# Weight streaming for the MoE experts: whole-matrix loads in the expert loop, a rotated ring of weight slots, and a new feature-to-partition layout

A Trainium2 kernel in raw Bass, reviewed for correctness before it was run.

## The reference

~~~python
import jax, jax.numpy as jnp
from jax import lax
import numpy as np
D_MODEL = 1024
BATCH = 1
SEQ = 256
DEPTH = 1
DEC_BATCH = 8
DEC_SEQ = 4
PAST_LEN = 2048
PAGE_SIZE = 128
D_RNN = D_MODEL
N_GATE_BLOCKS = 8
GATE_BLOCK = D_RNN // N_GATE_BLOCKS
CONV_A_WIDTH = 4
RG_C = 8.0
D_CONF = D_MODEL
CONF_WIDTH = 31
N_EXPERTS = 32
TOP_K = 4
D_EXPERT = D_MODEL
SWIGLU_LIMIT = 7.0
SWIGLU_ALPHA = 1.702
EPS = 1e-6
D_IN = D_RNN + 2 * D_CONF + 2 * D_MODEL
kernel_name = 'hawk_conformer_moe_parallel_step'
def rmsnorm(x, g):
    x32 = x.astype(jnp.float32)
    y = x32 * lax.rsqrt(jnp.mean(x32 * x32, axis=-1, keepdims=True) + EPS)
    return (y * g.astype(jnp.float32)).astype(x.dtype)
def layernorm(x, g, b):
    x32 = x.astype(jnp.float32)
    mu = jnp.mean(x32, axis=-1, keepdims=True)
    xc = x32 - mu
    y = xc * lax.rsqrt(jnp.mean(xc * xc, axis=-1, keepdims=True) + EPS)
    return (y * g.astype(jnp.float32) + b.astype(jnp.float32)).astype(x.dtype)
def causal_dwconv(x, buf, w, b):
    k = w.shape[0]
    xcat = jnp.concatenate([buf.astype(x.dtype), x], axis=1)
    y = lax.conv_general_dilated(xcat, w[:, None, :].astype(x.dtype), window_strides=(1,),
                                 padding='VALID', dimension_numbers=('NWC', 'WIO', 'NWC'),
                                 feature_group_count=x.shape[-1])
    return y + b, xcat[:, xcat.shape[1] - (k - 1):]
def block_diag(x, w, b):
    bsz, t, _ = x.shape
    xb = x.reshape(bsz, t, N_GATE_BLOCKS, GATE_BLOCK)
    y = jnp.einsum('btnc,ncd->btnd', xb, w)
    return y.reshape(bsz, t, D_RNN) + b
def rglru(x, h0, w_a, b_a, w_x, b_x, lam):
    r = jax.nn.sigmoid(block_diag(x, w_a, b_a).astype(jnp.float32))
    i = jax.nn.sigmoid(block_diag(x, w_x, b_x).astype(jnp.float32))
    log_a = -RG_C * r * jax.nn.softplus(-lam.astype(jnp.float32))
    a = jnp.exp(log_a)
    u = jnp.sqrt(-jnp.expm1(2.0 * log_a)) * (i * x.astype(jnp.float32))
    def step(h, au):
        a_t, u_t = au
        h = a_t * h + u_t
        return h, h
    h_last, hs = lax.scan(step, h0.astype(jnp.float32),
                          (jnp.swapaxes(a, 0, 1), jnp.swapaxes(u, 0, 1)))
    return jnp.swapaxes(hs, 0, 1).astype(x.dtype), h_last
def moe(x, w_router, b_router, w_gate, b_gate, w_up, b_up, w_down, b_down):
    bsz, t, d = x.shape
    xf = x.reshape(-1, d)
    logits = (xf @ w_router).astype(jnp.float32) + b_router.astype(jnp.float32)
    vals, idx = lax.top_k(logits, TOP_K)
    probs = jax.nn.softmax(vals, axis=-1)
    combine = jnp.einsum('nk,nke->ne', probs, jax.nn.one_hot(idx, N_EXPERTS, dtype=jnp.float32))
    out = jnp.zeros((xf.shape[0], d), jnp.float32)
    for e in range(N_EXPERTS):
        g = jnp.minimum(xf @ w_gate[e] + b_gate[e], SWIGLU_LIMIT)
        u = jnp.clip(xf @ w_up[e] + b_up[e], -SWIGLU_LIMIT, SWIGLU_LIMIT)
        hdn = (u + 1.0) * (g * jax.nn.sigmoid(SWIGLU_ALPHA * g))
        out = out + combine[:, e:e + 1] * (hdn @ w_down[e] + b_down[e]).astype(jnp.float32)
    return out.astype(x.dtype).reshape(bsz, t, d)
def layer(x, conv_a_buf, h0, conf_buf, g_mix, w_in, w_conv_a, b_conv_a, w_rg_a, b_rg_a,
          w_rg_x, b_rg_x, rg_lambda, w_conf_dw, b_conf_dw, g_conf_ln, b_conf_ln, w_conf_pw,
          b_conf_pw, w_out, g_ffn, w_router, b_router, w_gate, b_gate, w_up, b_up, w_down, b_down):
    hn = rmsnorm(x, g_mix)
    z = hn @ w_in
    o1 = D_RNN
    o2 = o1 + 2 * D_CONF
    o3 = o2 + D_MODEL
    xa, u_glu, gate_a, gate_b = z[..., :o1], z[..., o1:o2], z[..., o2:o3], z[..., o3:]
    xa_c, new_conv_a = causal_dwconv(xa, conv_a_buf, w_conv_a, b_conv_a)
    y_a, h_last = rglru(xa_c, h0, w_rg_a, b_rg_a, w_rg_x, b_rg_x, rg_lambda)
    v = u_glu[..., :D_CONF] * jax.nn.sigmoid(u_glu[..., D_CONF:])
    v_c, new_conf = causal_dwconv(v, conf_buf, w_conf_dw, b_conf_dw)
    y_b = jax.nn.silu(layernorm(v_c, g_conf_ln, b_conf_ln)) @ w_conf_pw + b_conf_pw
    m = jax.nn.sigmoid(gate_a) * y_a + jax.nn.sigmoid(gate_b) * y_b
    h = x + m @ w_out
    y = h + moe(rmsnorm(h, g_ffn), w_router, b_router, w_gate, b_gate, w_up, b_up, w_down, b_down)
    return y, new_conv_a, h_last, new_conf
def setup_inputs(seed: int = 0) -> dict:
    key = jax.random.key(seed)
    ks = jax.random.split(key, 40)
    f32 = jnp.float32
    nrm = lambda k, shape, s: jax.random.normal(k, shape, f32) * s
    L = DEPTH
    lam_u = jax.random.uniform(ks[10], (L, D_RNN), f32, minval=0.9, maxval=0.999)
    lam_s = lam_u ** (1.0 / RG_C)
    return {
        'x_prompt': nrm(ks[0], (BATCH, SEQ, D_MODEL), 1.0),
        'x_sample': nrm(ks[1], (DEC_BATCH, DEC_SEQ, D_MODEL), 1.0),
        'state_conv_a': nrm(ks[2], (L, DEC_BATCH, CONV_A_WIDTH - 1, D_RNN), 1.0),
        'state_h': nrm(ks[3], (L, DEC_BATCH, D_RNN), 0.5),
        'state_conf': nrm(ks[4], (L, DEC_BATCH, CONF_WIDTH - 1, D_CONF), 0.5),
        'g_mix': 1.0 + nrm(ks[5], (L, D_MODEL), 0.02),
        'w_in': nrm(ks[6], (L, D_MODEL, D_IN), D_MODEL ** -0.5),
        'w_conv_a': nrm(ks[7], (L, CONV_A_WIDTH, D_RNN), CONV_A_WIDTH ** -0.5),
        'b_conv_a': nrm(ks[8], (L, D_RNN), 0.02),
        'w_rg_a': nrm(ks[9], (L, N_GATE_BLOCKS, GATE_BLOCK, GATE_BLOCK), GATE_BLOCK ** -0.5),
        'b_rg_a': nrm(ks[11], (L, D_RNN), 0.02),
        'w_rg_x': nrm(ks[12], (L, N_GATE_BLOCKS, GATE_BLOCK, GATE_BLOCK), GATE_BLOCK ** -0.5),
        'b_rg_x': nrm(ks[13], (L, D_RNN), 0.02),
        'rg_lambda': jnp.log(lam_s) - jnp.log1p(-lam_s),
        'w_conf_dw': nrm(ks[14], (L, CONF_WIDTH, D_CONF), CONF_WIDTH ** -0.5),
        'b_conf_dw': nrm(ks[15], (L, D_CONF), 0.02),
        'g_conf_ln': 1.0 + nrm(ks[16], (L, D_CONF), 0.02),
        'b_conf_ln': nrm(ks[17], (L, D_CONF), 0.02),
        'w_conf_pw': nrm(ks[18], (L, D_CONF, D_MODEL), D_CONF ** -0.5),
        'b_conf_pw': nrm(ks[19], (L, D_MODEL), 0.02),
        'w_out': nrm(ks[20], (L, D_MODEL, D_MODEL), D_MODEL ** -0.5),
        'g_ffn': 1.0 + nrm(ks[21], (L, D_MODEL), 0.02),
        'w_router': nrm(ks[22], (L, D_MODEL, N_EXPERTS), D_MODEL ** -0.5),
        'b_router': nrm(ks[23], (L, N_EXPERTS), 0.01),
        'w_gate': nrm(ks[24], (L, N_EXPERTS, D_MODEL, D_EXPERT), D_MODEL ** -0.5),
        'b_gate': nrm(ks[25], (L, N_EXPERTS, D_EXPERT), 0.02),
        'w_up': nrm(ks[26], (L, N_EXPERTS, D_MODEL, D_EXPERT), D_MODEL ** -0.5),
        'b_up': nrm(ks[27], (L, N_EXPERTS, D_EXPERT), 0.02),
        'w_down': nrm(ks[28], (L, N_EXPERTS, D_EXPERT, D_MODEL), D_EXPERT ** -0.5),
        'b_down': nrm(ks[29], (L, N_EXPERTS, D_MODEL), 0.02),
        'g_final': 1.0 + nrm(ks[30], (D_MODEL,), 0.02),
    }
def reference(x_prompt, x_sample, state_conv_a, state_h, state_conf, g_mix, w_in, w_conv_a,
              b_conv_a, w_rg_a, b_rg_a, w_rg_x, b_rg_x, rg_lambda, w_conf_dw, b_conf_dw,
              g_conf_ln, b_conf_ln, w_conf_pw, b_conf_pw, w_out, g_ffn, w_router, b_router,
              w_gate, b_gate, w_up, b_up, w_down, b_down, g_final):
    layer_params = (g_mix, w_in, w_conv_a, b_conv_a, w_rg_a, b_rg_a, w_rg_x, b_rg_x, rg_lambda,
                    w_conf_dw, b_conf_dw, g_conf_ln, b_conf_ln, w_conf_pw, b_conf_pw, w_out,
                    g_ffn, w_router, b_router, w_gate, b_gate, w_up, b_up, w_down, b_down)
    bp = x_prompt.shape[0]
    hp, hs = x_prompt, x_sample
    p_conv_a, p_h, p_conf, s_conv_a, s_h, s_conf = [], [], [], [], [], []
    for l in range(DEPTH):
        lp = [p[l] for p in layer_params]
        hp, ca, hh, cf = layer(hp,
                               jnp.zeros((bp, CONV_A_WIDTH - 1, D_RNN), hp.dtype),
                               jnp.zeros((bp, D_RNN), jnp.float32),
                               jnp.zeros((bp, CONF_WIDTH - 1, D_CONF), hp.dtype),
                               *lp)
        p_conv_a.append(ca)
        p_h.append(hh)
        p_conf.append(cf)
        hs, ca, hh, cf = layer(hs, state_conv_a[l], state_h[l], state_conf[l], *lp)
        s_conv_a.append(ca)
        s_h.append(hh)
        s_conf.append(cf)
    y_prompt = rmsnorm(hp, g_final)
    y_sample = rmsnorm(hs, g_final)
    return (y_prompt, y_sample, jnp.stack(p_conv_a), jnp.stack(p_h), jnp.stack(p_conf),
            jnp.stack(s_conv_a), jnp.stack(s_h), jnp.stack(s_conf))
_drawn_inputs = setup_inputs
def setup_inputs(seed=0):
    import zlib
    import numpy as np
    out = dict(_drawn_inputs(seed))
    spreads = {}
    factors = {'b_rg_a': 12.833,
     'b_conf_ln': 3.131,
     'b_router': 3.109,
     'b_gate': 6.605,
     'b_up': 8.0,
     'b_down': 6.285,
     'g_final': 21.28,
     'b_rg_x': 5.056}
    for name, (base, spread) in spreads.items():
        noise = np.random.default_rng([zlib.crc32(name.encode()), seed]).standard_normal(out[name].shape)
        drawn = base * np.exp(spread * noise) if base else spread * noise
        out[name] = __import__('jax').numpy.asarray(drawn.astype(out[name].dtype))
    for name, factor in factors.items():
        out[name] = (out[name] * factor).astype(out[name].dtype)
    return out
~~~

## The kernel before

This version passed the check below.

Parts that the change does not touch are left out, as marked.

~~~python
from contextlib import ExitStack
import numpy as np
import concourse.bass as bass
from concourse import mybir
from concourse.alu_op_type import AluOpType as ALU
ACT = mybir.ActivationFunctionType
F32 = mybir.dt.float32
BF16 = mybir.dt.bfloat16
I32 = mybir.dt.int32
AX_X = mybir.AxisListType.X
P = 128
D = 1024
NT = D // P
T_P = 256
SEQS, STEPS = 8, 4
T_S = SEQS * STEPS
T = T_P + T_S
TILES = 3
T_PAD = TILES * P
KA, KC = 4, 31
HA, HC = KA - 1, KC - 1
E = 32
CAP = 64
EPS = 1e-6
RG_C = 8.0
LIMIT, ALPHA = 7.0, 1.702
W_DW, W_CA, B_CA, B_RA, B_RX, LAM, B_DW, G_LN, B_LN, B_PW = 0, 31, 35, 36, 37, 38, 39, 40, 41, 42
N_PAR = 43
SLOTS = 6
KQ = NT // 2
SLOT = 4096
MIX_CHUNKS = 14
EARLY = 8
TILE_ORDER = (2, 0, 1)
BK_GU, BK_D, BK_X, BK_SEL, BK_HT, BK_OUT = 0, 2, 3, 4, 5, 6
BANKS = 7
OUT_BANKS = (BK_OUT, BK_GU, BK_SEL)
# ... lines 38 to 61 left out
JOBS = mixer_jobs()
JOB = {name: j for j, (name, _) in enumerate(JOBS)}
def emptied_before(j, who):
    return sum(w == who for _, w in JOBS[:j + 1])
def build(nc, A, O):
    with ExitStack() as ctx:
        def sb(name, shape, dt=F32):
            return ctx.enter_context(nc.sbuf_tensor(name, shape, dt))
        def sem(name):
            return ctx.enter_context(nc.semaphore(name))
# ... lines 72 to 100 left out
        WS = 21504
# ... lines 102 to 107 left out
        TW = NT * T
        XA_W, VX_W = HA + T_P + SEQS * (HA + STEPS), HC + T_P + SEQS * (HC + STEPS)
# ... lines 110 to 139 left out
        R_VS, R_XP = HC, HC + T_S
        R_XS = R_XP + HA
        N_NEW = R_XS + SEQS * HA
# ... lines 143 to 172 left out
        ps = ctx.enter_context(nc.psum_tensor("ps", [P, 8, 512], F32))
# ... lines 174 to 262 left out
        s_sum = sem("output_complete")
        s_fin = sem("final_rows_ready")
        s_end = sem("results_stored")
        def flat(ap):
            n = len(ap.shape)
            return ap if n == 2 else ap.rearrange({3: "a b c -> (a b) c", 4: "a b c d -> (a b c) d"}[n])
        w_in = A["w_in"][0].rearrange("(p k) n -> p k n", k=NT)
        w_pw = A["w_conf_pw"][0].rearrange("(k p) n -> p k n", p=P)
        w_out = A["w_out"][0].rearrange("(k p) n -> p k n", p=P)
        w_gate = A["w_gate"][0].rearrange("e (q p k) n -> e q p (k n)", q=2, k=KQ)
        w_up = A["w_up"][0].rearrange("e (q p k) n -> e q p (k n)", q=2, k=KQ)
        w_down = A["w_down"][0].rearrange("e (q p k) n -> e q p (k n)", q=2, k=KQ)
        HALF = SLOT // 2
        def cols(t):
            return slice(t // KQ * 512 + t % KQ, (t // KQ + 1) * 512, KQ)
        def slot_half(n, h):
            return ring[:, n % SLOTS, h * HALF:(h + 1) * HALF]
        def w_in_cols(n, h):
            if n < 4:
                return D + h * D + n * 256
            return [0, 0, 3 * D, 3 * D, 4 * D, 4 * D][n - 4] + (n % 2) * 512 + h * 256
        def later(e, n):
            return 2 if type(e) is not int or e > n else 0
        def gu_chunk(e, q):
            return 6 * e - 3 + q - later(e, EARLY + 1)
        def d_chunk(e, q):
            return 6 * e + 7 + q - later(e, EARLY) - (4 if type(e) is int and e == E - 1 else 0)
        N_CHUNKS = d_chunk(E - 1, 1) + 1
        def mix_landed(n):
            return 32 * (n // SLOTS + 1) - (16 if n % SLOTS == 0 else 0)
        def slot_of(m):
            return (MIX_CHUNKS + m) % SLOTS
        def landed_by(m0, e=0):
            n = MIX_CHUNKS + m0
            in_mixer = (MIX_CHUNKS - 1 - n % SLOTS) // SLOTS + 1
            held = 16 if n % SLOTS == 0 else 0
            apart = 16 if type(m0) is int and m0 >= N_CHUNKS and slot_of(m0) in (slot_of(N_CHUNKS - 2), slot_of(N_CHUNKS - 1)) else 0
            return 32 * in_mixer + 16 * (n // SLOTS + 1 - in_mixer) + 16 * e - held - apart
        LAST_FILL = ["vb1", "vb3", "vb5", "vb7", "xa3", "xa7", "ga3", "ga7", "gb3", "gb7", "pw7", "pw7", "out10", "out11"]
        EA = lambda name: emptied_before(JOB[name], "a")
        EV = lambda name: emptied_before(JOB[name], "v")
        CONV_MID = 2 * (KC // 2) + 4
        N_STORES, N_ST = 16 * 3, 16 * (SEQS + 3)
        N_CONV, N_XC = NT * (KC + 2), 2 * NT * KA
        def longest(eng):
            eng.wait_ge(s_cnt, 1)
            return eng.value_load(counts[0:1, E:E + 1], min_val=0, max_val=T)
        def more_pieces(eng, most, piece, before=None, after=None):
            with eng.If(most > CAP):
                done = eng.alloc_register("pieces_done")
                eng.reg_mov(done, 0)
                with eng.Fori(1, -(-T // CAP)) as r:
                    if before is not None:
                        before(r)
                    with eng.Fori(0, E) as e:
                        count = eng.value_load(counts[0:1, bass.ds(e, 1)], min_val=0, max_val=T)
                        with eng.If(count > r * CAP):
                            piece(e, eng.snap(done), r)
                            eng.reg_add(done, done, 1)
                if after is not None:
                    after()
        with nc.Block() as block:
            @block.sync
            def _(sp):
                for i in range(2):
                    sp.dma_start(acc[:, i, :], A["x_prompt"][0, i * P:(i + 1) * P, :]).then_inc(s_x[i], 16)
                for n in range(MIX_CHUNKS):
                    if n == 2:
                        sp.dma_start(sta_rows[0:SEQS * HA, :], flat(A["state_conv_a"][0])).then_inc(s_sta, 16)
                        sp.dma_start(sta_rows[SEQS * HA:SEQS * KA, :], A["state_h"][0]).then_inc(s_sta, 16)
                        sp.dma_start(stc_rows[0:SEQS * HC // 2],
                                     flat(A["state_conf"][0]).rearrange("(h p) d -> p h d", h=2)).then_inc(s_stc, 16)
                    if n == 4:
                        for m, name in enumerate(("w_rg_a", "w_rg_x")):
                            sp.dma_start(w_rg[:, m], A[name][0].rearrange("n c d -> c n d")).then_inc(s_wrg, 16)
                        sp.dma_start(w_rt[:].rearrange("p (q k) e -> p q k e", q=2),
                                     A["w_router"][0].rearrange("(q p k) e -> p q k e", q=2, k=KQ)).then_inc(s_rt, 16)
                        sp.dma_start(b_rt[:], A["b_router"].to_broadcast([P, E])).then_inc(s_rt, 16)
                        sp.dma_start(g_ffn[:].rearrange("p (q k) -> p q k", q=2),
                                     A["g_ffn"][0].rearrange("(q p k) -> p q k", q=2, k=KQ)).then_inc(s_rt, 16)
                    if n >= SLOTS:
                        sp.wait_ge(filled, JOB[LAST_FILL[n - SLOTS]] + 1)
                    for h in range(2):
                        if n < 10:
                            c = w_in_cols(n, h)
                            dst = slot_half(n, h).rearrange("p (k n) -> p k n", k=NT)
                            sp.dma_start(dst, w_in[:, :, c:c + 256]).then_inc(s_va if n + h == 0 else landed[n % SLOTS], 16)
                        elif n < 12:
                            k = 4 * (n - 10) + 2 * h
                            dst = slot_half(n, h).rearrange("p (k n) -> p k n", k=2)
                            sp.dma_start(dst, w_pw[:, k:k + 2, :]).then_inc(landed[n % SLOTS], 16)
                        else:
                            dst = slot_half(n, h).rearrange("p (k n) -> p k n", k=4)
                            cols = slice((n - 12) * 512, (n - 11) * 512)
                            sp.dma_start(dst, w_out[:, 4 * h:4 * h + 4, cols]).then_inc(landed[n % SLOTS], 16)
                def load(e, m, slot, kind, q):
                    if type(m) is int and m < SLOTS:
                        sp.wait_ge(filled, JOB[LAST_FILL[MIX_CHUNKS - SLOTS + m]] + 1)
                    else:
                        sp.wait_ge(used, m - SLOTS + 1)
                    src = (w_gate, w_up)[q // 2][e, q % 2] if kind == "gu" else w_down[e, q]
                    sp.dma_start(ring[:, slot, :], src).then_inc(landed[slot], 16)
                def load_gu(e, q):
                    m = q - 1 if e == 0 else gu_chunk(e, q)
                    load(e, m, slot_of(m), "gu", q)
                load_gu(0, 1)
                sp.wait_ge(empt_a, EA("st1"))
                sp.dma_start(flat(O[4][0]), st_rows[0:HC, :]).then_inc(s_st, 16)
                for s in range(SEQS):
                    sp.dma_start(O[7][0][s, HC - STEPS:, :], st_rows[R_VS + s * STEPS:R_VS + (s + 1) * STEPS, :]).then_inc(s_st, 16)
                sp.dma_start(flat(O[2][0]), st_rows[R_XP:R_XS, :]).then_inc(s_st, 16)
                sp.dma_start(flat(O[5][0]), st_rows[R_XS:N_NEW, :]).then_inc(s_st, 16)
                sp.wait_ge(filled, JOB["i7"] + 1)
                for k in range(2):
                    sp.dma_start(early_down[k], w_down[EARLY, k // KQ, :, k % KQ * D:(k % KQ + 1) * D]).then_inc(s_early, 16)
                load_gu(0, 2)
                load_gu(0, 3)
                load_gu(1, 0)
                sp.wait_ge(filled, JOB["ho1"] + 1)
                sp.wait_ge(s_m, NT)
                for h in range(2):
                    sp.dma_start(first_gu[:, h * HALF:(h + 1) * HALF], w_gate[0, 0, :, h * HALF:(h + 1) * HALF]).then_inc(s_first, 16)
                load_gu(1, 1)
                sp.wait_ge(filled, JOB["out11"] + 1)
                load_gu(1, 2)
                def load_early(k):
                    sp.dma_start(early_down[k], w_down[EARLY, k // KQ, :, k % KQ * D:(k % KQ + 1) * D]).then_inc(s_early, 16)
                sp.wait_ge(s_st, N_ST)
                load_early(3)
                sp.wait_ge(filled, JOB["logits1"] + 1)
                load_early(2)
                sp.wait_ge(s_split, 3 * TILES)
                for h in range(2):
                    sp.dma_start(spare[:, h * HALF:(h + 1) * HALF],
                                 w_down[EARLY, 1, :, h * HALF:(h + 1) * HALF]).then_inc(s_early, 16)
                load_gu(1, 3)
                for q in range(2):
                    load(0, d_chunk(0, q), slot_of(d_chunk(0, q)), "d", q)
                most = longest(sp)
                for e in range(2, EARLY + 2):
                    for q in range(4):
                        load_gu(e, q)
                    for q in range(2 if e - 1 != EARLY else 0):
                        load(e - 1, d_chunk(e - 1, q), slot_of(d_chunk(e - 1, q)), "d", q)
                with sp.Fori(EARLY + 2, E) as e:
                    for q in range(4):
                        load(e, gu_chunk(e, q), slot_of(gu_chunk(EARLY + 2, q)), "gu", q)
                    for q in range(2):
                        load(e - 1, d_chunk(e - 1, q), slot_of(d_chunk(EARLY + 1, q)), "d", q)
                w_last = A["w_down"][0][E - 1].rearrange("(q p k) n -> q p k n", q=2, k=KQ)
                for c in range(2):
                    m = d_chunk(E - 1, c)
                    sp.wait_ge(used, m - SLOTS + 1)
                    for q in range(2):
                        here = (s_right, s_last)[q] if c else s_left
                        sp.dma_start(slot_half(MIX_CHUNKS + m, q).rearrange("p (k n) -> p k n", k=KQ),
                                     w_last[q, :, :, c * 512:(c + 1) * 512]).then_inc(here, 16)
                def load_piece(e, n, r):
                    for q in range(6):
                        load(e, N_CHUNKS + 6 * n + q, slot_of(N_CHUNKS + q), "gu" if q < 4 else "d", q % 4)
                more_pieces(sp, most, load_piece, after=lambda: sp.wait_ge(s_fin, 2 * TILES))
                for i in range(TILES):
                    sp.wait_ge(s_fin, i + 1)
                    dst = O[0][0, i * P:(i + 1) * P, :] if i < 2 else flat(O[1])
                    sp.dma_start(dst, h_tok[0:min(P, T - i * P), i, :]).then_inc(s_end, 16)
                sp.wait_ge(s_end, 48)
            @block.gpsimd
            def _(pool):
# ... lines 431 to 434 left out
                pool.wait_ge(s_seed, 1)
                pool.affine_select(out=ident[:], in_=ident[:], compare_op=ALU.not_equal, fill=1.0, base=0,
                                   pattern=[[-1, P]], channel_multiplier=1).then_inc(s_const, 1)
                pool.wait_ge(s_seed, 2)
                pool.affine_select(out=tri[:], in_=tri[:], compare_op=ALU.is_gt, fill=0.0, base=0,
                                   pattern=[[1, P]], channel_multiplier=-1).then_inc(s_const, 1)
                pool.iota(slot_no[:], [[1, CAP]], base=0, channel_multiplier=0,
# ... lines 442 to 536 left out
            def _(act):
# ... lines 538 to 541 left out
                def empty(name):
                    act.wait_ge(filled, JOB[name] + 1)
                    return bank(JOB[name])
                def square(i, dst, sums):
                    act.activation(dst, acc[:, i, :], ACT.Square, accum_out=stat[:, sums + i:sums + i + 1]).then_inc(s_sq, 1)
                def root(i, n, means):
                    act.wait_ge(s_ms, n)
# ... lines 549 to 654 left out
                def turned(k, b):
                    act.wait_ge(s_htp, k + 1)
                    act.copy(hid_t[:, b], ps[:, BK_HT, :].rearrange("p (k q s) -> p k q s", k=KQ, q=2)).then_inc(s_hts, 1)
                def sigmoid(k):
                    act.wait_ge(s_gc, k + 1)
# ... lines 660 to 665 left out
                def output(k, d, last_chunk, bk=BK_D):
                    if type(k) is int and k == EARLY:
                        act.wait_ge(s_dearly, 1)
                    else:
                        act.wait_ge(used, last_chunk + 1)
                    for h in range(2):
                        ins = act.copy(y_e[d * CAP:(d + 1) * CAP, h * 512:(h + 1) * 512], ps[h * CAP:(h + 1) * CAP, bk, :])
# ... lines 673 to 696 left out
                def last_output(c, halves, done):
                    act.wait_ge(used, d_chunk(E - 1, c) + 1)
                    for h in halves:
                        ins = act.copy(y_e[CAP:2 * CAP, c * 512 + h * 256:c * 512 + (h + 1) * 256],
# ... lines 701 to 739 left out
            def _(pe):
                def fill(name):
                    j = JOB[name]
                    if j >= BANKS:
# ... lines 744 to 747 left out
                    return bank(j)
                def turn(dst, src):
                    k = src.shape[0]
                    return nc.tensor.transpose(dst, src, ident[0:k, 0:k])
# ... lines 752 to 766 left out
                for k in range(BANKS, NT):
                    fill(f"hn{k}")
                    for i in range(TILES):
                        turn_x(k, i)
                def w_in_job(name, n, h, i):
                    w = slot_half(n, h).rearrange("p (k n) -> p k n", k=NT)
                    z = fill(name)
                    for k in range(NT):
                        if name == "va0":
# ... lines 776 to 779 left out
                def turn_params():
                    pe.wait_ge(s_par, 160)
                    z = fill("par")
                    for c in range(NT):
                        ins = turn(z[:, c * N_PAR:(c + 1) * N_PAR], par_rows[0:N_PAR, c * P:(c + 1) * P])
                    ins.then_inc(filled, 1)
                def turn_states():
                    pe.wait_ge(s_sta, 32)
                    z = fill("sta")
                    for c in range(NT):
                        ins = turn(z[:, c * 32:(c + 1) * 32], sta_rows[0:32, c * P:(c + 1) * P])
                    ins.then_inc(filled, 1)
                    pe.wait_ge(s_stc, 16)
                    rows = SEQS * HC // 2
                    for i in range(4):
                        z = fill(f"stc{i}")
                        for c in range(2):
                            for h in range(2):
                                src = stc_rows[0:rows, h, (2 * i + c) * P:(2 * i + c + 1) * P]
                                ins = turn(z[:, (2 * c + h) * rows:(2 * c + h + 1) * rows], src)
                        ins.then_inc(filled, 1)
                for n in range(4):
                    pe.wait_ge(*((landed[n % SLOTS], mix_landed(n)) if n else (s_va, 16)))
                    for i in range(2):
                        w_in_job(f"va{2 * n + i}", n, 0, i)
                        if n + i == 0:
                            pe.wait_ge(landed[0], mix_landed(0))
                        w_in_job(f"vb{2 * n + i}", n, 1, i)
                        if n + i == 0:
                            turn_params()
                    if n == 0:
                        turn_states()
                def w_in_block(name, n0, tiles=range(NT)):
                    for c in tiles:
                        n = n0 + c // 4
                        pe.wait_ge(landed[n % SLOTS], mix_landed(n))
                        w_in_job(f"{name}{c}", n, c % 4 // 2, c % 2)
                w_in_block("xa", 4)
                w_in_block("ga", 6, range(4))
                w_in_block("ga", 6, range(4, NT))
                w_in_block("gb", 8, (0, 1))
                pe.wait_ge(s_vsum, NT - 1)
                nc.tensor.matmul(fill("mean")[:, 0:T], ones[:], v_sum, start=True, stop=True).then_inc(filled, 1)
                w_in_block("gb", 8, (2, 3, 4))
                z = fill("var")
                pe.wait_ge(s_vsq, NT - 1)
                nc.tensor.matmul(z[:, 0:T], ones[:], v_sq[0], start=True, stop=True).then_inc(filled, 1)
                def turn_new_states():
                    pe.wait_ge(s_new, 4)
                    for h in range(2):
                        z = fill(f"st{h}")
                        for c in range(4):
                            ins = turn(z[0:N_NEW, c * P:(c + 1) * P], new_cols[:, 4 * h + c, :])
                        ins.then_inc(filled, 1)
                pe.wait_ge(s_wrg, 32)
                for c in range(NT):
                    if c == 3:
                        w_in_block("gb", 8, (5,))
                        turn_new_states()
                    pe.wait_ge(s_xc, 4 * KA * (c // 2 + 1))
                    for m, name in enumerate(("r", "i")):
                        z = fill(f"{name}{c}")
                        nc.tensor.matmul(z[:, 0:T], w_rg[:, m, c, :], xc[:, c, :], start=True, stop=True).then_inc(filled, 1)
                w_in_block("gb", 8, (6, 7))
                for n in (10, 11):
                    pe.wait_ge(landed[n % SLOTS], mix_landed(n))
                pe.wait_ge(s_s, NT)
                w4 = [slot_half(10 + k // 4, k % 4 // 2).rearrange("p (k n) -> p k n", k=2)[:, k % 2] for k in range(NT)]
                for c in range(NT):
                    z = fill(f"pw{c}")
                    for k in range(NT):
                        ins = nc.tensor.matmul(z[:, 0:T], w4[k][:, c * P:(c + 1) * P], vc[:, k, :],
                                               start=(k == 0), stop=(k == NT - 1))
                    ins.then_inc(filled, 1)
                pe.wait_ge(s_hs, 1)
                for h in range(2):
                    z = fill(f"ho{h}")
                    for c in range(4):
                        ins = turn(z[0:1 + SEQS, c * P:(c + 1) * P], xc[:, 4 * h + c, T_P - 1::STEPS])
                    ins.then_inc(filled, 1)
                for n in (12, 13):
                    pe.wait_ge(landed[n % SLOTS], mix_landed(n))
                def w_out_cols(k, h):
                    return slot_half(12 + h, k // 4).rearrange("p (k n) -> p k n", k=4)[:, k % 4]
                pe.wait_ge(s_m, NT)
                def out_rows(i, halves=(0, 1)):
                    for h in halves:
                        z = fill(f"out{i}{h}")
                        for k in range(NT):
                            ins = nc.tensor.matmul(z[:, :], mt[:, k, i * P:(i + 1) * P], w_out_cols(k, h),
                                                   start=(k == 0), stop=(k == NT - 1))
                        ins.then_inc(filled, 1)
                def turn_h(i):
                    pe.wait_ge(s_hn, TILE_ORDER.index(i) + 1)
                    for h in range(2):
                        z = fill(f"ht{i}{'ab'[h]}")
                        for k in range(4):
                            ins = turn(z[:, k * P:(k + 1) * P], h_tok[:, i, cols(4 * h + k)])
                        ins.then_inc(filled, 1)
                def logits(i):
                    pe.wait_ge(s_rt, 48)
                    z = fill(f"logits{i}")
                    for k in range(NT):
                        if k % 4 == 0:
                            pe.wait_ge(empt_v, EV(f"ht{i}{'ab'[k // 4]}"))
                        ins = nc.tensor.matmul(z[:, 0:E], h_cm[:, k, i * P:(i + 1) * P], w_rt[:, k, :],
                                               start=(k == 0), stop=(k == NT - 1))
                    ins.then_inc(filled, 1)
                z = fill("out2")
                for k in range(NT):
                    for c in range(4):
# ... lines 891 to 912 left out
                def gather(k, b):
                    pe.wait_ge(s_sel, k + 1)
                    if not (type(k) is int and k == 0):
                        pe.wait_ge(s_xe, k)
                    for t in range(NT):
                        z = ps[:, BK_X, t * CAP:(t + 1) * CAP]
                        for s in range(3):
                            for i in range(2):
                                nc.tensor.matmul(z, h_split[:, s, i, cols(t)], sel[:, i, b, :],
                                                 start=(s == 0 and i == 0), stop=False)
                        ins = nc.tensor.matmul(z, h_rows[:, cols(t)], sel[:, 2, b, :], start=False, stop=True)
                    ins.then_inc(s_xg, 1)
                def gather_pair(e, half):
# ... lines 926 to 928 left out
                    for n in range(4):
                        t = 4 * half + n
                        z = ps[:, BK_X, n * 2 * CAP:(n + 1) * 2 * CAP]
                        for s in range(3):
                            for i in range(2):
                                nc.tensor.matmul(z, h_split[:, s, i, cols(t)], sel[:, i].rearrange("p b s -> p (b s)"),
                                                 start=(s == 0 and i == 0), stop=False)
                        ins = nc.tensor.matmul(z, h_rows[:, cols(t)], sel[:, 2].rearrange("p b s -> p (b s)"),
                                               start=False, stop=True)
                    ins.then_inc(s_xg, 1)
                def gate_up_bias(k, b, m, bk=BK_GU):
                    if m == 0:
                        pe.wait_ge(s_pick, k + 1)
                    if not (type(k) is int and k < 2):
                        pe.wait_ge((s_gc, s_uc)[m], k)
                    for h in range(2):
                        nc.tensor.matmul(ps[h * CAP:(h + 1) * CAP, bk + m, :], pick[:, b, 0, :],
                                         bias[:, m, h * 512:(h + 1) * 512], start=True, stop=False)
                def gate_up_rows(b, q, w, last=False, bk=BK_GU):
                    w = w.rearrange("p (k n) -> p k n", k=KQ)
                    for t in range(KQ):
                        for h in range(2):
                            ins = nc.tensor.matmul(ps[h * CAP:(h + 1) * CAP, bk + q // 2, :], x_e[:, KQ * (q % 2) + t, b, :],
                                                   w[:, t, h * 512:(h + 1) * 512], start=False, stop=(last and t == KQ - 1))
                    return ins
                def gate_up_chunk(b, q, slot, fill, bk=BK_GU, last=None):
                    pe.wait_ge(landed[slot], fill)
                    gate_up_rows(b, q, ring[:, slot, :], q % 2 == 1 if last is None else last, bk).then_inc(used, 1)
                def gate_up(k, b, slots, fills, spread=None, early_waits=None, paired=True):
                    gate_up_bias(k, b, 0)
                    pe.wait_ge(s_xe, k + (2 - b if paired else 1))
                    for q in range(4):
                        if q == 2:
                            gate_up_bias(k, b, 1)
                        gate_up_chunk(b, q, slots[q], fills[q])
                        if spread is not None and q < TILES:
                            if q == TILES - 1:
                                early_waits()
                            spread(q)
                def turn_selection(k, g):
                    pe.wait_ge(s_selw, k + 1)
                    if not (type(g) is int and g == 0):
                        pe.wait_ge(s_sts, g)
                    for i in range(TILES):
                        ins = turn(ps[:, BK_SEL, i * P:(i + 1) * P], sel_w[:, i].rearrange("p d s -> p (d s)"))
                    ins.then_inc(s_stp, 1)
                def hidden_ready(k):
                    pe.wait_ge(s_hid, k + 1)
                    if not (type(k) is int and k == 0):
                        pe.wait_ge(s_hts, k)
                def turn_hidden(k):
                    for t in range(KQ):
                        ins = turn(ps[:, BK_HT, t * P:(t + 1) * P], hid[:, t::KQ])
                    ins.then_inc(s_htp, 1)
                def down_bias(k, b, bk=BK_D):
                    pe.wait_ge(s_hts, k + 1)
                    pe.wait_ge(s_pickd, k + 1)
                    if not (type(k) is int and k == 0):
                        if bk == BK_D:
                            pe.wait_ge(s_y, k)
# ... lines 989 to 991 left out
                        nc.tensor.matmul(ps[h * CAP:(h + 1) * CAP, bk, :], pick[:, b, 1, :],
                                         bias[:, 2, h * 512:(h + 1) * 512], start=True, stop=False)
                def down_rows(b, k0, rows, bk=BK_D):
                    for k, w in enumerate(rows, k0):
                        for h in range(2):
                            ins = nc.tensor.matmul(ps[h * CAP:(h + 1) * CAP, bk, :], hid_t[:, b, k % KQ, k // KQ, :],
                                                   w[:, h * 512:(h + 1) * 512], start=False, stop=(k == NT - 1))
                    return ins
                def down_chunk(b, q, slot, fill, bk=BK_D):
                    pe.wait_ge(landed[slot], fill)
                    down_rows(b, 4 * q, [ring[:, slot, t * D:(t + 1) * D] for t in range(4)], bk).then_inc(used, 1)
                def down(k, b, slots, fills, gathered=None):
                    for q in range(2):
                        if gathered is not None:
                            gather_pair(gathered, q)
                        if q == 0:
                            down_bias(k, b)
                        down_chunk(b, q, slots[q], fills[q])
                def spread_tile(k, g, i, rows=P, bk=None):
                    if i == 0:
                        pe.wait_ge(s_y, k + 1)
                        pe.wait_ge(s_sts, g + 1)
                    if bk is None:
                        bk = BK_OUT
                        if not (type(g) is int and g == 0 and i == 0):
                            pe.wait_ge(s_add, TILES * g + i)
                    if i < 2 or rows < P:
                        for h in range(2):
                            ins = nc.tensor.matmul(ps[:, bk + h, :], sel_t[0:rows, i * P:(i + 1) * P],
                                                   y_e[0:rows, h * 512:(h + 1) * 512], start=True, stop=True)
                    else:
                        for c in range(4):
                            ins = nc.tensor.matmul(ps[c * T_S:(c + 1) * T_S, bk, 0:256], sel_t[:, 2 * P:T],
                                                   y_e[:, c * 256:(c + 1) * 256], start=True, stop=True)
                    ins.then_inc(s_sc, 1)
                def slots_from(m0, n):
                    return [slot_of(m0 + q) for q in range(n)]
                def fills_from(m0, n, e=0):
                    return [landed_by(m0 + q, e) for q in range(n)]
                assert JOB["rank"] % BANKS != BK_X
                pe.wait_ge(empt_v, EV("logits1"))
                pe.wait_ge(s_split, 3 * TILES)
                pe.wait_ge(s_btab, 3)
                pe.wait_ge(s_zrow, 1)
                gather(0, 0)
                pe.wait_ge(empt_v, EV("rank"))
                slots, fills = slots_from(0, 7), fills_from(0, 7)
                for m in range(2):
                    gate_up_bias(0, 0, m)
                pe.wait_ge(s_xe, 1)
                for q in range(1, 4):
                    gate_up_chunk(0, q, slots[q - 1], fills[q - 1], last=(q == 3))
                gather(1, 1)
                for m in range(2):
                    gate_up_bias(1, 1, m, BK_OUT)
                pe.wait_ge(s_xe, 2)
                gate_up_chunk(1, 0, slots[3], fills[3], BK_OUT)
                pe.wait_ge(s_first, 32)
                gate_up_rows(0, 0, first_gu, True).then_inc(s_gu0, 1)
                for q in range(1, 4):
                    gate_up_chunk(1, q, slots[3 + q], fills[3 + q], BK_OUT)
                hidden_ready(0)
                turn_hidden(0)
                down(0, 0, slots_from(d_chunk(0, 0), 2), fills_from(d_chunk(0, 0), 2), 2)
                def ring_place(chunk, e, n, since):
                    if type(e) is int:
                        return slots_from(chunk(e, 0), n), fills_from(chunk(e, 0), n)
                    first = EARLY + 2 if chunk is gu_chunk else EARLY + 1
                    return slots_from(chunk(first, 0), n), fills_from(chunk(first, 0), n, since)
                def expert(e, b, pair, since=None):
                    gate_up(e, b, *ring_place(gu_chunk, e, 4, since),
                            (lambda i: spread_tile(e - 2, pair - 1, i)) if b else None,
                            (lambda: hidden_ready(e - 1)) if b else None)
# ... lines 1065 to 1067 left out
                    turn_hidden(e - 1)
                    if type(e) is not int or e < E - 1:
                        if type(e) is int and e - 1 == EARLY:
                            gather_pair(e + 1, 0)
# ... lines 1072 to 1117 left out
                for q in range(2):
                    ins = last_down(0, q)
                ins.then_inc(used, 1)
                pe.wait_ge(s_y, E - 1)
                last_bias(1)
                pe.wait_ge(s_right, 16)
                last_down(1, 0)
                pe.wait_ge(s_last, 16)
                last_down(1, 1).then_inc(used, 1)
                pe.wait_ge(s_gc, E)
                pe.wait_ge(s_uc, E)
# ... lines 1129 to 1152 left out
            def _(dve):
# ... lines 1154 to 1161 left out
                V = nc.vector
# ... lines 1163 to 1204 left out
                V.tensor_scalar(lamw[:, 5, :], lamw[:, 2, :], RG_C / 2, None, ALU.mult).then_inc(s_sp, 1)
                def convolve(c, taps, hist, src, dst, w_row, b_row, done):
                    s4 = src[:, :, hist + T_P:].rearrange("p c (s t) -> p c s t", s=SEQS)
                    d4 = dst[:, :, T_P:].rearrange("p c (s t) -> p c s t", s=SEQS)
# ... lines 1209 to 1330 left out
                def choose(i):
# ... lines 1332 to 1342 left out
                    V.tensor_copy(mask_h[:, i, :], mask[:, i, :]).then_inc(s_mask, 1)
                dve.wait_ge(s_rt, 48)
                complete(2)
                norm(2)
# ... lines 1347 to 1394 left out
                def clamp_gate(k, last_chunk):
                    if type(k) is int and k == 0:
                        dve.wait_ge(s_gu0, 1)
                    else:
                        dve.wait_ge(used, last_chunk + 1)
                        dve.wait_ge(s_hid, k)
                    V.tensor_scalar(g_e, pair_ps(0, k), LIMIT, None, ALU.min).then_inc(s_gc, 1)
                def clamp_up(k, last_chunk):
                    if not (type(k) is int and k == 0):
                        dve.wait_ge(used, last_chunk + 1)
                    V.tensor_scalar(u_e, pair_ps(1, k), LIMIT, -LIMIT, ALU.min, ALU.max).then_inc(s_uc, 1)
                def hidden(k):
# ... lines 1407 to 1500 left out
                def last_mean(i):
                    dve.wait_ge(s_sq, 2 * TILES + i + 1)
                    V.tensor_scalar(stat[:, 3 + i:4 + i], stat[:, i:i + 1], stat[:, 12 + i:13 + i], D * EPS, ALU.add,
                                    ALU.add).then_inc(s_ms, 1)
                dve.wait_ge(used, d_chunk(E - 1, 1) + 1)
                V.tensor_copy(y_e[CAP:2 * CAP, 768:1024], ps[CAP:2 * CAP, BK_D, 0:256]).then_inc(s_yb, 1)
                last_add(0, 0)
# ... lines 1508 to 1543 left out
_INS = ["x_prompt", "x_sample", "state_conv_a", "state_h", "state_conf", "g_mix", "w_in", "w_conv_a", "b_conv_a",
# ... lines 1545 to 1547 left out
_OUTS = [(1, T_P, D), (SEQS, STEPS, D), (1, 1, HA, D), (1, 1, D), (1, 1, HC, D), (1, SEQS, HA, D), (1, SEQS, D),
         (1, SEQS, HC, D)]
def kernel(**inputs):
# ... lines 1551 to 1554 left out
    for name in _INS:
        a = np.ascontiguousarray(inputs[name])
        arrays[f"in_{name}"] = a
        given[name] = nc.dram_tensor(f"in_{name}", a.shape, mybir.dt.from_np(a.dtype), kind="ExternalInput").ap()
    outs = [nc.dram_tensor(f"out_{i}", shape, F32, kind="ExternalOutput").ap() for i, shape in enumerate(_OUTS)]
# ... lines 1560 to 1563 left out
~~~

## The change

The change lets the rolled expert loop fetch each gate, up and down matrix with one large DMA into two adjacent ring slots, in place of two smaller ones. To make every pair start at an even slot, the ring is rotated by one through `place(n)`. Gate and up rows are laid out as `(p k)`, so each partition reads one contiguous run, and the router weights, `g_ffn` and the gathered columns follow that layout. A build-time table, `LANDED`, replaces the closed-form landing counts and leaves out the second chunk of a pair, which its partner's wait covers.

~~~diff
--- before.py
+++ after.py
@@ -268,16 +268,18 @@
             return ap if n == 2 else ap.rearrange({3: "a b c -> (a b) c", 4: "a b c d -> (a b c) d"}[n])
         w_in = A["w_in"][0].rearrange("(p k) n -> p k n", k=NT)
         w_pw = A["w_conf_pw"][0].rearrange("(k p) n -> p k n", p=P)
         w_out = A["w_out"][0].rearrange("(k p) n -> p k n", p=P)
-        w_gate = A["w_gate"][0].rearrange("e (q p k) n -> e q p (k n)", q=2, k=KQ)
-        w_up = A["w_up"][0].rearrange("e (q p k) n -> e q p (k n)", q=2, k=KQ)
+        w_gate = A["w_gate"][0].rearrange("e (p k) n -> e p (k n)", k=NT)
+        w_up = A["w_up"][0].rearrange("e (p k) n -> e p (k n)", k=NT)
         w_down = A["w_down"][0].rearrange("e (q p k) n -> e q p (k n)", q=2, k=KQ)
         HALF = SLOT // 2
         def cols(t):
-            return slice(t // KQ * 512 + t % KQ, (t // KQ + 1) * 512, KQ)
+            return slice(t, D, NT)
+        def place(n):
+            return (n + 1) % SLOTS
         def slot_half(n, h):
-            return ring[:, n % SLOTS, h * HALF:(h + 1) * HALF]
+            return ring[:, place(n), h * HALF:(h + 1) * HALF]
         def w_in_cols(n, h):
             if n < 4:
                 return D + h * D + n * 256
             return [0, 0, 3 * D, 3 * D, 4 * D, 4 * D][n - 4] + (n % 2) * 512 + h * 256
@@ -290,15 +292,25 @@
         N_CHUNKS = d_chunk(E - 1, 1) + 1
         def mix_landed(n):
             return 32 * (n // SLOTS + 1) - (16 if n % SLOTS == 0 else 0)
         def slot_of(m):
-            return (MIX_CHUNKS + m) % SLOTS
-        def landed_by(m0, e=0):
-            n = MIX_CHUNKS + m0
-            in_mixer = (MIX_CHUNKS - 1 - n % SLOTS) // SLOTS + 1
-            held = 16 if n % SLOTS == 0 else 0
-            apart = 16 if type(m0) is int and m0 >= N_CHUNKS and slot_of(m0) in (slot_of(N_CHUNKS - 2), slot_of(N_CHUNKS - 1)) else 0
-            return 32 * in_mixer + 16 * (n // SLOTS + 1 - in_mixer) + 16 * e - held - apart
+            return place(MIX_CHUNKS + m)
+        def count_landings():
+            count, at = [0] * SLOTS, {}
+            for n in range(MIX_CHUNKS):
+                count[place(n)] += 32 if n else 16
+            for m in range(gu_chunk(EARLY + 2, 0)):
+                count[slot_of(m)] += 16
+                at[m] = count[slot_of(m)]
+            for m in range(gu_chunk(EARLY + 2, 0), N_CHUNKS - 2, 2):
+                count[slot_of(m)] += 16
+                at[m] = count[slot_of(m)]
+            for m in range(N_CHUNKS, N_CHUNKS + 6):
+                count[slot_of(m)] += 16
+                at[m] = count[slot_of(m)]
+            return at
+        LANDED = count_landings()
+        assert slot_of(gu_chunk(EARLY + 2, 0)) % 2 == 0
         LAST_FILL = ["vb1", "vb3", "vb5", "vb7", "xa3", "xa7", "ga3", "ga7", "gb3", "gb7", "pw7", "pw7", "out10", "out11"]
         EA = lambda name: emptied_before(JOB[name], "a")
         EV = lambda name: emptied_before(JOB[name], "v")
         CONV_MID = 2 * (KC // 2) + 4
@@ -334,34 +346,32 @@
                                      flat(A["state_conf"][0]).rearrange("(h p) d -> p h d", h=2)).then_inc(s_stc, 16)
                     if n == 4:
                         for m, name in enumerate(("w_rg_a", "w_rg_x")):
                             sp.dma_start(w_rg[:, m], A[name][0].rearrange("n c d -> c n d")).then_inc(s_wrg, 16)
-                        sp.dma_start(w_rt[:].rearrange("p (q k) e -> p q k e", q=2),
-                                     A["w_router"][0].rearrange("(q p k) e -> p q k e", q=2, k=KQ)).then_inc(s_rt, 16)
+                        sp.dma_start(w_rt[:], A["w_router"][0].rearrange("(p k) e -> p k e", k=NT)).then_inc(s_rt, 16)
                         sp.dma_start(b_rt[:], A["b_router"].to_broadcast([P, E])).then_inc(s_rt, 16)
-                        sp.dma_start(g_ffn[:].rearrange("p (q k) -> p q k", q=2),
-                                     A["g_ffn"][0].rearrange("(q p k) -> p q k", q=2, k=KQ)).then_inc(s_rt, 16)
+                        sp.dma_start(g_ffn[:], A["g_ffn"][0].rearrange("(p k) -> p k", k=NT)).then_inc(s_rt, 16)
                     if n >= SLOTS:
                         sp.wait_ge(filled, JOB[LAST_FILL[n - SLOTS]] + 1)
                     for h in range(2):
                         if n < 10:
                             c = w_in_cols(n, h)
                             dst = slot_half(n, h).rearrange("p (k n) -> p k n", k=NT)
-                            sp.dma_start(dst, w_in[:, :, c:c + 256]).then_inc(s_va if n + h == 0 else landed[n % SLOTS], 16)
+                            sp.dma_start(dst, w_in[:, :, c:c + 256]).then_inc(s_va if n + h == 0 else landed[place(n)], 16)
                         elif n < 12:
                             k = 4 * (n - 10) + 2 * h
                             dst = slot_half(n, h).rearrange("p (k n) -> p k n", k=2)
-                            sp.dma_start(dst, w_pw[:, k:k + 2, :]).then_inc(landed[n % SLOTS], 16)
+                            sp.dma_start(dst, w_pw[:, k:k + 2, :]).then_inc(landed[place(n)], 16)
                         else:
                             dst = slot_half(n, h).rearrange("p (k n) -> p k n", k=4)
                             cols = slice((n - 12) * 512, (n - 11) * 512)
-                            sp.dma_start(dst, w_out[:, 4 * h:4 * h + 4, cols]).then_inc(landed[n % SLOTS], 16)
+                            sp.dma_start(dst, w_out[:, 4 * h:4 * h + 4, cols]).then_inc(landed[place(n)], 16)
                 def load(e, m, slot, kind, q):
                     if type(m) is int and m < SLOTS:
                         sp.wait_ge(filled, JOB[LAST_FILL[MIX_CHUNKS - SLOTS + m]] + 1)
                     else:
                         sp.wait_ge(used, m - SLOTS + 1)
-                    src = (w_gate, w_up)[q // 2][e, q % 2] if kind == "gu" else w_down[e, q]
+                    src = (w_gate, w_up)[q // 2][e, :, q % 2 * SLOT:(q % 2 + 1) * SLOT] if kind == "gu" else w_down[e, q]
                     sp.dma_start(ring[:, slot, :], src).then_inc(landed[slot], 16)
                 def load_gu(e, q):
                     m = q - 1 if e == 0 else gu_chunk(e, q)
                     load(e, m, slot_of(m), "gu", q)
@@ -380,9 +390,9 @@
                 load_gu(1, 0)
                 sp.wait_ge(filled, JOB["ho1"] + 1)
                 sp.wait_ge(s_m, NT)
                 for h in range(2):
-                    sp.dma_start(first_gu[:, h * HALF:(h + 1) * HALF], w_gate[0, 0, :, h * HALF:(h + 1) * HALF]).then_inc(s_first, 16)
+                    sp.dma_start(first_gu[:, h * HALF:(h + 1) * HALF], w_gate[0, :, h * HALF:(h + 1) * HALF]).then_inc(s_first, 16)
                 load_gu(1, 1)
                 sp.wait_ge(filled, JOB["out11"] + 1)
                 load_gu(1, 2)
                 def load_early(k):
@@ -403,13 +413,16 @@
                     for q in range(4):
                         load_gu(e, q)
                     for q in range(2 if e - 1 != EARLY else 0):
                         load(e - 1, d_chunk(e - 1, q), slot_of(d_chunk(e - 1, q)), "d", q)
+                def load_matrix(m, slot, src, dims):
+                    sp.wait_ge(used, m + 2 - SLOTS)
+                    sp.dma_start(ring[:, slot:slot + 2, :].rearrange(dims), src).then_inc(landed[slot], 16)
                 with sp.Fori(EARLY + 2, E) as e:
-                    for q in range(4):
-                        load(e, gu_chunk(e, q), slot_of(gu_chunk(EARLY + 2, q)), "gu", q)
-                    for q in range(2):
-                        load(e - 1, d_chunk(e - 1, q), slot_of(d_chunk(EARLY + 1, q)), "d", q)
+                    for q, w in ((0, w_gate), (2, w_up)):
+                        load_matrix(gu_chunk(e, q), slot_of(gu_chunk(EARLY + 2, q)), w[e], "p q n -> p (q n)")
+                    load_matrix(d_chunk(e - 1, 0), slot_of(d_chunk(EARLY + 1, 0)),
+                                w_down[e - 1].rearrange("q p n -> p q n"), "p q n -> p q n")
                 w_last = A["w_down"][0][E - 1].rearrange("(q p k) n -> q p k n", q=2, k=KQ)
                 for c in range(2):
                     m = d_chunk(E - 1, c)
                     sp.wait_ge(used, m - SLOTS + 1)
@@ -798,9 +811,9 @@
                                 src = stc_rows[0:rows, h, (2 * i + c) * P:(2 * i + c + 1) * P]
                                 ins = turn(z[:, (2 * c + h) * rows:(2 * c + h + 1) * rows], src)
                         ins.then_inc(filled, 1)
                 for n in range(4):
-                    pe.wait_ge(*((landed[n % SLOTS], mix_landed(n)) if n else (s_va, 16)))
+                    pe.wait_ge(*((landed[place(n)], mix_landed(n)) if n else (s_va, 16)))
                     for i in range(2):
                         w_in_job(f"va{2 * n + i}", n, 0, i)
                         if n + i == 0:
                             pe.wait_ge(landed[0], mix_landed(0))
@@ -811,9 +824,9 @@
                         turn_states()
                 def w_in_block(name, n0, tiles=range(NT)):
                     for c in tiles:
                         n = n0 + c // 4
-                        pe.wait_ge(landed[n % SLOTS], mix_landed(n))
+                        pe.wait_ge(landed[place(n)], mix_landed(n))
                         w_in_job(f"{name}{c}", n, c % 4 // 2, c % 2)
                 w_in_block("xa", 4)
                 w_in_block("ga", 6, range(4))
                 w_in_block("ga", 6, range(4, NT))
@@ -841,9 +854,9 @@
                         z = fill(f"{name}{c}")
                         nc.tensor.matmul(z[:, 0:T], w_rg[:, m, c, :], xc[:, c, :], start=True, stop=True).then_inc(filled, 1)
                 w_in_block("gb", 8, (6, 7))
                 for n in (10, 11):
-                    pe.wait_ge(landed[n % SLOTS], mix_landed(n))
+                    pe.wait_ge(landed[place(n)], mix_landed(n))
                 pe.wait_ge(s_s, NT)
                 w4 = [slot_half(10 + k // 4, k % 4 // 2).rearrange("p (k n) -> p k n", k=2)[:, k % 2] for k in range(NT)]
                 for c in range(NT):
                     z = fill(f"pw{c}")
@@ -857,9 +870,9 @@
                     for c in range(4):
                         ins = turn(z[0:1 + SEQS, c * P:(c + 1) * P], xc[:, 4 * h + c, T_P - 1::STEPS])
                     ins.then_inc(filled, 1)
                 for n in (12, 13):
-                    pe.wait_ge(landed[n % SLOTS], mix_landed(n))
+                    pe.wait_ge(landed[place(n)], mix_landed(n))
                 def w_out_cols(k, h):
                     return slot_half(12 + h, k // 4).rearrange("p (k n) -> p k n", k=4)[:, k % 4]
                 pe.wait_ge(s_m, NT)
                 def out_rows(i, halves=(0, 1)):
@@ -951,9 +964,10 @@
                             ins = nc.tensor.matmul(ps[h * CAP:(h + 1) * CAP, bk + q // 2, :], x_e[:, KQ * (q % 2) + t, b, :],
                                                    w[:, t, h * 512:(h + 1) * 512], start=False, stop=(last and t == KQ - 1))
                     return ins
                 def gate_up_chunk(b, q, slot, fill, bk=BK_GU, last=None):
-                    pe.wait_ge(landed[slot], fill)
+                    if fill is not None:
+                        pe.wait_ge(landed[slot], fill)
                     gate_up_rows(b, q, ring[:, slot, :], q % 2 == 1 if last is None else last, bk).then_inc(used, 1)
                 def gate_up(k, b, slots, fills, spread=None, early_waits=None, paired=True):
                     gate_up_bias(k, b, 0)
                     pe.wait_ge(s_xe, k + (2 - b if paired else 1))
@@ -997,9 +1011,10 @@
                             ins = nc.tensor.matmul(ps[h * CAP:(h + 1) * CAP, bk, :], hid_t[:, b, k % KQ, k // KQ, :],
                                                    w[:, h * 512:(h + 1) * 512], start=False, stop=(k == NT - 1))
                     return ins
                 def down_chunk(b, q, slot, fill, bk=BK_D):
-                    pe.wait_ge(landed[slot], fill)
+                    if fill is not None:
+                        pe.wait_ge(landed[slot], fill)
                     down_rows(b, 4 * q, [ring[:, slot, t * D:(t + 1) * D] for t in range(4)], bk).then_inc(used, 1)
                 def down(k, b, slots, fills, gathered=None):
                     for q in range(2):
                         if gathered is not None:
@@ -1026,9 +1041,10 @@
                     ins.then_inc(s_sc, 1)
                 def slots_from(m0, n):
                     return [slot_of(m0 + q) for q in range(n)]
                 def fills_from(m0, n, e=0):
-                    return [landed_by(m0 + q, e) for q in range(n)]
+                    fills = [LANDED.get(m0 + q) for q in range(n)]
+                    return [f if f is None else f + 16 * e for f in fills]
                 assert JOB["rank"] % BANKS != BK_X
                 pe.wait_ge(empt_v, EV("logits1"))
                 pe.wait_ge(s_split, 3 * TILES)
                 pe.wait_ge(s_btab, 3)
~~~

## The check

The check is the build for the chip, then a run in the instruction-level simulator with its race detector on. The run must end, and the outputs must be finite and agree with the reference within bounds. The ways it can end:

A. it passes
B. a data race: two accesses to the same memory (SBUF, PSUM or DRAM) that nothing orders, a PSUM bank conflict among them
C. a semaphore race: a wait that different increments can meet, or an increment or clear that is not ordered with a wait and can change what the wait sees
D. deadlock or hang: instructions wait on each other for ever, whether the build finds the cycle, the simulator stops, or the run times out
E. NaN or inf turns up in an output or on the way
F. wrong values: finite, but they differ from the reference by more than the check allows
G. a read of memory that was never written or still holds another tile's data, or an access out of bounds
H. the build refuses the kernel: no space, an operand or instruction that the hardware rules do not allow, or a check of the builder such as low-precision accumulation
I. the chip stops the program with an error

## The review, before the run

**Mixer slots and `landed`, highest risk.** `place(n) = (n + 1) % SLOTS` moves mixer chunk 0 from slot 0 to slot 1. Its first half still signals `s_va`. Its second half now signals `landed[place(0)]`, which is `landed[1]`. PE's waits were rewritten to `landed[place(n)]` in the `va` loop, in `w_in_block`, and for chunks 10 to 13. One wait between `va0` and `vb0` was not: `pe.wait_ge(landed[0], mix_landed(0))`.

With numbers, `mix_landed(0)` is 16. The first increments of `landed[0]` come from the chunk with `place(n) == 0`, which is n = 5. Both halves of that chunk add 16 each.

- The wait does not hang. n = 5 is below `SLOTS`, so SP issues it without waiting on `filled`.
- The wait does not order the data. `vb0` reads `slot_half(0, 1)`, the second half of ring slot 1, whose DMA increments only `landed[1]`. PE has not waited on `landed[1]` by then; its first such wait is 48, for chunk 6 in `ga0`.
- SP issues chunk 0 before chunk 5, but that does not make this wait show that chunk 0 has landed. The Trainium skill, "DMA: Bandwidth & Descriptors", says DMAs of one issuing engine do not complete in FIFO order and only the full 16 means that all data landed. The kernel's separate `s_va`, `s_right` and `s_last` follow the same rule.
- The wait is also ambiguous. Two unordered DMAs take `landed[0]` from 0 to 32, and either could satisfy the wait for 16.

The write of chunk 0's second half and `vb0`'s weight read are therefore unordered. In a timed run chunk 0 lands long before chunk 5, so the numbers would probably be right. The detector should still object: to the read right after the wait passes, or to the semaphore itself.

**Other mixer counts.** Slot 1 reaches 16, 48 and 80 for n = 0, 6 and 12, equal to `mix_landed`. Every other slot takes 32 per chunk. Reuse follows `LAST_FILL` by n, so rotation preserves it. Safe.

**Paired loads.** `gu_chunk(10, 0)` is 55, in slot 4; 57 is in slot 0; `d_chunk(9, 0)` is 59, in slot 2. All are even, so `slot:slot + 2` stays inside six slots. `used >= m + 2 - SLOTS` covers the old occupants of both slots; for m = 55 it waits for 51, so chunks 49 and 50 are finished. Safe.

**`LANDED`.** Chunks 0 to 54 count singly, and 55 to 185 in steps of two. Each even slot gains 16 per expert, matching `f + 16 * e`. An even chunk from 56 to 186 gets `None`, and PE has already waited for its partner. The last down matrix, 187 and 188, uses `s_left`, `s_right` and `s_last` and is not counted. Overflow pieces 189 to 194 occupy slots 0 to 5 and add 16 per piece. Safe.

**Layout.** `cols(t) = slice(t, D, NT)` puts feature 8p + t on partition p. `w_gate` and `w_up` use `(p k)`; slot q % 2 holds k from 4(q % 2), and `x_e[:, KQ * (q % 2) + t]` matches it. `w_rt`, `g_ffn` and `first_gu` agree. `w_down` and `hid[:, t::KQ]` keep their old pairing. Safe.

**Shapes.** Gate and up loads are [128, 8192] on both sides; the down load is [128, 2, 4096] on both. No accumulation flags, PSUM banks or arithmetic change.

**Least trust:** the literal `landed[0]` before `vb0`. Whether the memory race or the ambiguous wait is reported first is the open question. The matmul read follows the released wait at once, while the second half of chunk 5 lands about 1 MiB of transfer later, so the memory race looks earlier.

A 6%, B 52%, C 34%, D 2%, E 1%, F 2%, G 1%, H 2%, I 0%.

Forecast: B.

## The result

The version failed with a semaphore race.

~~~text
SemaphoreRace: PE (I-1145) waits for semaphore $119 slot0_landed >= 16, which can be met by SP (I-72) (incremented it to 16) and also by SP (I-73) (incremented it to 32): on hardware the wait may pass after either.
~~~

## The repair

A later version passed the same check. Against the failing version:

~~~diff
--- before.py
+++ after.py
@@ -810,19 +810,19 @@
                             for h in range(2):
                                 src = stc_rows[0:rows, h, (2 * i + c) * P:(2 * i + c + 1) * P]
                                 ins = turn(z[:, (2 * c + h) * rows:(2 * c + h + 1) * rows], src)
                         ins.then_inc(filled, 1)
                 for n in range(4):
                     pe.wait_ge(*((landed[place(n)], mix_landed(n)) if n else (s_va, 16)))
                     for i in range(2):
                         w_in_job(f"va{2 * n + i}", n, 0, i)
                         if n + i == 0:
-                            pe.wait_ge(landed[0], mix_landed(0))
+                            pe.wait_ge(landed[place(0)], mix_landed(0))
                         w_in_job(f"vb{2 * n + i}", n, 1, i)
                         if n + i == 0:
                             turn_params()
                     if n == 0:
                         turn_states()
                 def w_in_block(name, n0, tiles=range(NT)):
                     for c in tiles:
                         n = n0 + c // 4
                         pe.wait_ge(landed[place(n)], mix_landed(n))
~~~

## Why

**The fault.** The change moves mixer chunk n from ring slot `n % SLOTS` to `place(n)`, which is `return (n + 1) % SLOTS`. The signalling side follows: the load now ends in `.then_inc(s_va if n + h == 0 else landed[place(n)], 16)`. One wait on the consuming side does not. Between `va0` and `vb0`, PE still executes `pe.wait_ge(landed[0], mix_landed(0))`.

**The arithmetic.** `mix_landed(0)` is 32 * (0 // 6 + 1) - 16 = 16. Under the old numbering this was exact. Chunk 0's first half signalled `s_va`, so only its second half brought `landed[0]` to 16. The next increments of `landed[0]` came from chunk 6, which SP loads only after `sp.wait_ge(filled, JOB[LAST_FILL[n - SLOTS]] + 1)` for `vb1`. PE produces `vb1` after this wait, so exactly one increment could meet it.

Under the new numbering, `place(0)` is 1, so chunk 0's second half raises `landed[1]`. The first chunk with `place(n) == 0` is n = 5. Both of its halves add 16 to `landed[0]`, with no wait by SP between the two. They take the semaphore to 16 and to 32.

By that count, I-72 and I-73 in the message are the two halves of chunk 5. I-1145 is PE's wait for 16.

**What lies under the message.** The wait also names the wrong event. `vb0` reads `slot_half(0, 1)`, the upper half of ring slot 1. Its DMA reports only on `landed[1]`, and PE's next wait on that semaphore is for 48, at chunk 6 in `ga0`. Nothing in the printed code therefore orders that DMA before the read. The only report shown is the one on the semaphore, so this memory race was not seen reported.

**The repair.** One line changes: `pe.wait_ge(landed[place(0)], mix_landed(0))`. The wait is now on `landed[1]`. That semaphore takes 16 from chunk 0's second half and nothing more until chunk 6, whose load waits for `vb1`. `vb1` follows the wait in PE's program order. One increment can meet the wait, and it is the increment of the DMA that fills what `vb0` reads. This cures both the ambiguity and the missing order, and does not merely silence the check.

**What has nothing to do with it.** The repair leaves these as they were, and the repaired version passed:

- the paired loads through `load_matrix`;
- the `LANDED` table and its `None` entries;
- the `(p k)` layout of `w_gate`, `w_up`, `w_rt` and `g_ffn`;
- `cols(t)`.

**What is not settled.** The evidence does not show whether the simulator would also have flagged the weight read had the semaphore check been silent. It does not show at what simulated time PE reached the wait. It shows no output values for the failing version.

## On a chip

It could do harm on a chip: the released wait does not prove that the DMA that fills `slot_half(0, 1)` has landed, so `vb0` could multiply by bytes that have not landed. The Trainium skill, "DMA: Bandwidth & Descriptors", says completion is not FIFO per issuing engine and that two DMAs in flight on one semaphore can fill its count between them. Chunk 0 is issued well before chunk 5, so wrong values would probably be rare; no chip run is shown.

## The review in hindsight

The review named the cause, with the right numbers: the literal `landed[0]`, chunk 5 as the source of its first increments, 16 and 32 against a wait for 16, and a `vb0` read of bytes whose DMA increments only `landed[1]`. It chose another letter, B at 52% against C at 34%.

The step that went wrong is "The matmul read follows the released wait at once, while the second half of chunk 5 lands about 1 MiB of transfer later, so the memory race looks earlier." This assumes that PE was already blocked at the wait when the first half of chunk 5 landed, and that the report order follows landing times. Neither was checked. PE does the transposes and `va0` before it reaches the wait, so both halves may already have landed; the printed code does not settle that.

What the code did show is that the ambiguity belongs to the wait itself, and that the wait stands before the `vb0` read in PE's program order. Two unordered increments of 16 on a fresh semaphore against a wait for 16 make a complete semaphore race without any later access. That pointed to C more firmly than the timing argument pointed to B, though how the detector orders its reports could not be read from the code.

## What to carry to other kernels

When a mapping from chunks to slots and their semaphores is renumbered, search for every literal index as well as every use of the old formula; one wait left on a fixed index may still be satisfied, by another chunk's DMA. For each wait on a semaphore that DMAs raise, list the sets of increments that can have brought the semaphore to that value when it passes, and check that there is one such set, whatever order they land in, and that it, or another wait before the read, covers the DMAs of the data read next; a wait for 32 on two unordered DMAs of 16 meets this, a wait for 16 does not. A wait for 16 on a semaphore that two unordered DMAs each raise by 16 is a fault in itself, whatever is read afterwards.
